# A change to a kernel

A Trainium2 kernel in Tile. Each change is traced through the code before it is run; then its result is given, and at the end why.

## The inputs

From the reference program:

~~~python
D_MODEL = 1024
BATCH = 1
SEQ = 256
DEPTH = 2
N_MIXERS = 2
N_MAMBA = (DEPTH + 1) // 2
N_MOBA = DEPTH // 2
SSM_EXPAND = 2
SSM_D_INNER = SSM_EXPAND * D_MODEL
SSM_HEAD_DIM = 64
SSM_HEADS = SSM_D_INNER // SSM_HEAD_DIM
SSM_GROUPS = 8
SSM_HEADS_PER_GROUP = SSM_HEADS // SSM_GROUPS
SSM_STATE = 128
SSM_CONV = 4
SSM_CHUNK = 256
SSM_CONV_DIM = SSM_D_INNER + 2 * SSM_GROUPS * SSM_STATE
SSM_IN_DIM = SSM_D_INNER + SSM_CONV_DIM + SSM_HEADS
ATTN_HEAD_DIM = 64
ATTN_HEADS = D_MODEL // ATTN_HEAD_DIM
MOBA_BLOCK = 256
MOBA_TOPK = 3
MOBA_Q_CHUNK = 16
ALIBI_MAX_BIAS = 8.0
D_FF = 2816
RMS_EPS = 1e-6
N_CONV_LAYERS = (DEPTH + N_MIXERS - 1) // N_MIXERS
N_NSA_LAYERS = DEPTH // N_MIXERS
CONV_WIDTH = 31
N_HEADS = 16
HEAD_DIM = 64
N_KV = 4
GROUP = N_HEADS // N_KV
ROT_DIM = HEAD_DIM // 4
ROPE_THETA = 500000.0
CMP_LEN = 32
CMP_STRIDE = 16
CMP_HIDDEN = 256
SEL_LEN = 64
SEL_TOPK = 16
WINDOW = 512
Q_BLOCK = 128
FFN_CONV_WIDTH = 3
EPS = 1e-6
PROJ_COLS = sum(PROJ_SIZES)
def setup_inputs(seed=0):
    out = dict(first_inputs(seed))
    for name, value in second_inputs(seed + 1).items():
        if name != "x":
            out[name + "_2"] = value
    return out
def setup_inputs(seed=0):
    import zlib
    import numpy as np
    out = dict(_drawn_inputs(seed))
    spreads = {}
    factors = {'ssm_conv_b': 6.036,
     'ssm_d': 4.882,
     'ssm_norm_w': 2.967,
     'conv_b_pw1_2': 3.838,
     'conv_ln_b_2': 4.021,
     'nsa_q_norm_2': 8.0,
     'nsa_kc_norm_2': 8.0,
     'nsa_ks_norm_2': 8.0,
     'nsa_kw_norm_2': 8.0,
     'nsa_pe_k_2': 8.0,
     'ffn_b_dw_2': 4.318}
    for name, (base, spread) in spreads.items():
        noise = np.random.default_rng([zlib.crc32(name.encode()), seed]).standard_normal(out[name].shape)
        drawn = base * np.exp(spread * noise) if base else spread * noise
        out[name] = __import__('jax').numpy.asarray(drawn.astype(out[name].dtype))
    for name, factor in factors.items():
        out[name] = (out[name] * factor).astype(out[name].dtype)
    return out
~~~

## The kernel

This version passes the check below. Parts that the changes do not touch are left out, as marked.

~~~python
import math
from contextlib import ExitStack
import numpy as np
import concourse.bass as bass
import concourse.tile as tile
from concourse import mybir
F32 = mybir.dt.float32
F32R = mybir.dt.float32r
BF16 = mybir.dt.bfloat16
I32 = mybir.dt.int32
AF = mybir.ActivationFunctionType
ALU = mybir.AluOpType
AX = mybir.AxisListType
PSUM = bass.MemoryType.PSUM
P = 128
T = 256
NT = T // P
D = 1024
KT = D // P
DFF = 2816
NPAIR = DFF // 256
PIECE = 1024
CHUNK = 2 * PIECE
RAW_BUFS = 3
HL_BUFS = 6
EPS = 1e-6
class Weights:
    def __init__(self, K, plan):
# ... lines 29 to 38 stand in the diff
        self.ready = {}
# ... lines 40 to 83 stand in the diff
            self._one()
        r = self.ready.pop(self.nw_get)
# ... lines 86 to 94 stand in the diff
                    fn()
                else:
                    nxt.append((c - 1, fn))
            self.deferred = nxt
    def defer(self, c, fn):
        self.deferred.append((c, fn))
class Kern:
    def __init__(self, tc, ins, ctx):
        self.tc, self.nc, self.ins = tc, tc.nc, ins
        nc = self.nc
        e = ctx.enter_context
        self.const = e(tc.tile_pool(name="const", bufs=1))
        self.raw_p = e(tc.tile_pool(name="raw_p", bufs=RAW_BUFS))
        self.hl_p = e(tc.tile_pool(name="hl_p", bufs=HL_BUFS))
        self.big = e(tc.tile_pool(name="big", bufs=1))
        self.work = e(tc.tile_pool(name="work", bufs=2))
        self.small = e(tc.tile_pool(name="small", bufs=2))
        self.ps_d = e(tc.tile_pool(name="ps_d", bufs=1, space=PSUM))
        self.ps_g = e(tc.tile_pool(name="ps_g", bufs=1, space=PSUM))
        self.ps_t = e(tc.tile_pool(name="ps_t", bufs=2, space=PSUM))
# ... lines 115 to 122 left out
        self.rows = self.mod_ctx.enter_context(tc.tile_pool(name="rows", bufs=2))
# ... lines 124 to 131 left out
        return self.ps_t.tile([P, 512], F32, name="tr", tag="tr")
# ... lines 133 to 139 left out
    def rsqrt(self, w, n=1, mul=1.0):
# ... lines 141 to 149 left out
        for it, ww in enumerate((w, w4[:], w16[:])):
# ... lines 151 to 160 left out
            y2 = self.small.tile([np_, n], F32, name=f"rs_y{it}", tag=f"rs_y{it}_{n}", bufs=(4 if it == 2 else 2))
# ... lines 162 to 173 left out
    def bcast_row(self, name, pool=None, n=D, tag=None):
        t = (pool or self.rows).tile([P, n], F32, name=tag or name, tag=tag or name)
        src = self.ins[name]
        self.nc.gpsimd.dma_start(out=t[:], in_=src.partition_broadcast(P))
        return t
    def mod_start(self, m):
        self.mods[m] = {"acc": {}}
    def mod_piece(self, m, sec, kt, raw):
        nc = self.nc
        st = self.mods.setdefault(m, {})
        if kt == 0:
            acc = self.rows.tile([P, D], F32, name="macc", tag="macc", bufs=1)
            nc.gpsimd.memset(acc[:], 0.0)
            nc.gpsimd.dma_start(out=acc[0:1, :], in_=self.ins["mod_b"][m:m + 1, sec * D:(sec + 1) * D])
            st["acc"] = acc
        acc = st["acc"]
        nc.vector.scalar_tensor_tensor(acc[:], raw, self.c_act[:, kt:kt + 1], acc[:], op0=ALU.mult, op1=ALU.add)
        if kt == KT - 1:
            nm = ("m_a", "m_s", "m_g")[sec]
            row = st[nm] = self.rows.tile([P, D], F32, name=nm, tag=nm, bufs=max(sec, 1))
            if sec == 0:
                nc.gpsimd.dma_start(out=row[:], in_=self.ins["norm_g"][m:m + 1, :].broadcast_to([P, D]))
            def fin(hf, hi, lo):
                s = slice(hf * 512, (hf + 1) * 512)
                ps = self.pst()
                nc.tensor.matmul(ps[:], self.ones_r[:], hi[:], start=True, stop=False)
                nc.tensor.matmul(ps[:], self.ones_r[:], lo[:], start=False, stop=True)
                if sec == 0:
                    nc.vector.scalar_tensor_tensor(row[:, s], ps[:], 1.0, row[:, s], op0=ALU.add, op1=ALU.mult)
                else:
                    nc.scalar.activation(row[:, s], ps[:], AF.Copy,
                                         scale=(0.5 if sec == 2 and m % 3 != 1 else 1.0))
            for hf in range(2):
                s = slice(hf * 512, (hf + 1) * 512)
                hi = self.rows.tile([P, 512], F32R, name="mhi", tag="mhi")
                lo = self.rows.tile([P, 512], F32R, name="mlo", tag="mlo")
                nc.scalar.activation(hi[:], acc[:, s], AF.Copy)
                nc.vector.tensor_tensor(lo[:], acc[:, s], hi[:].bitcast(F32), op=ALU.subtract)
                if m == self.m0 and sec < 2:
                    fin(hf, hi, lo)
                else:
                    self.W.defer(2 + hf, lambda hf=hf, hi=hi, lo=lo: fin(hf, hi, lo))
    def norm_rows(self, t, a_row, s_row, rstd=None):
        nc = self.nc
        xa = self.x[:, t, :]
        if rstd is None:
            rstd = self.row_stats(xa)
        if rstd is False:
            rstd = 1.0
        hs = []
        for hf in range(2):
# ... lines 225 to 227 left out
            if s_row is not None:
                nc.vector.tensor_tensor(h[:], h[:], s_row[:, s], op=ALU.add)
            hs.append(h)
# ... lines 231 to 248 left out
    def resid(self, t, hf, ps, gate_row, scale=None):
        nc = self.nc
        s = slice(hf * 512, (hf + 1) * 512)
        xs = self.x[:, t, s]
        if gate_row is None:
            if scale is None:
                nc.vector.tensor_tensor(xs, ps, xs, op=ALU.add)
            else:
                nc.vector.scalar_tensor_tensor(xs, ps, scale, xs, op0=ALU.mult, op1=ALU.add)
            return
        tmp = self.work.tile([P, 512], F32, name="rtmp", tag="rtmp", bufs=1)
        if scale is None:
            nc.vector.tensor_tensor(tmp[:], ps, gate_row[:, s], op=ALU.mult)
        else:
            nc.vector.scalar_tensor_tensor(tmp[:], ps, scale, gate_row[:, s], op0=ALU.mult, op1=ALU.mult)
        nc.vector.tensor_tensor(xs, tmp[:], xs, op=ALU.add)
    def ffn(self, m, prep, post):
        nc, W = self.nc, self.W
        gate = lambda: self.mods[m]["m_g"]
# ... lines 268 to 273 stand in the diff
            nc.scalar.activation(sg[:], gu[:, 0:256], AF.Silu)
            h = wk.tile([P, 256], F32, name="hid", tag="hid", bufs=3)
            nc.vector.tensor_tensor(h[:], sg[:], gu[:, 256:512], op=ALU.mult)
            return h
        def trans(hs, jp):
            ps = self.pst()
            hi = wk.tile([P, 2, T], F32R, name="hidhi", tag="hidhi")
            lo = wk.tile([P, 2, T], F32R, name="hidlo", tag="hidlo")
            for t in range(NT):
                for q in range(2):
                    self.transpose(ps[:, q * T + t * P: q * T + (t + 1) * P], hs[t][:, q * P:(q + 1) * P])
            f = lambda a: a.rearrange("p a b -> p (a b)")
            nc.scalar.activation(f(hi[:]), ps[:], AF.Copy)
            nc.vector.tensor_tensor(f(lo[:]), ps[:], f(hi[:]).bitcast(F32), op=ALU.subtract)
            hid[jp] = (hi, lo)
        def down(acc, jp, q, piece, ts):
            hi, lo = hid[jp]
            for t in ts:
                for hf in range(2):
# ... lines 293 to 295 left out
                    last = jp == NPAIR - 1 and q == 1
                    self.mm3(acc[t * 2 + hf][:], (hi[:, q, k], lo[:, q, k]), (piece[0][:, s], piece[1][:, s]),
                             first, last)
# ... lines 299 to 304 left out
        for jp in range(NPAIR):
# ... lines 306 to 308 left out
            if skew:
                ps = []
                for t in range(NT):
                    if jp == 0:
                        prep(t)
                    for i in range(4):
                        if t == 0:
                            ps.append(W.get())
# ... lines 317 to 320 left out
            else:
                for i in range(4):
                    pc = W.get()
# ... lines 324 to 331 left out
            elif jp < NPAIR - 1:
                for q in range(2):
                    pc = W.get()
                    down(acc, jp - 1, q, pc, range(NT))
                    W.done()
                trans(hs, jp)
            else:
                pcs = [W.get() for _ in range(2)]
                for q in range(2):
                    down(acc, jp - 1, q, pcs[q], [0])
                trans(hs, jp)
                pcs += [W.get() for _ in range(2)]
                for q in range(2):
                    down(acc, jp, q, pcs[2 + q], [0])
                for hf in range(2):
                    self.resid(0, hf, acc[hf][:], gate())
                post(0)
                for q in range(2):
                    down(acc, jp - 1, q, pcs[q], [1])
                    W.done()
                for q in range(2):
                    down(acc, jp, q, pcs[2 + q], [1])
                    W.done()
# ... lines 355 to 360 stand in the diff
        ctx = ExitStack()
        e = ctx.enter_context
        sb = e(tc_pool(self, "ssm_sb", 1))
        pa = ExitStack()
        wa = pa.enter_context(tc_pool(self, "ssm_a", 2))
        dr = e(self.tc.tile_pool(name="ssm_dr", bufs=1, space=bass.MemoryType.DRAM))
        G, R, HD = 8, 4, 64
        vec = nc.vector
        def small_in(nm, shape, src, bcast=False):
            t = sb.tile(shape, F32, name=nm)
            nc.gpsimd.dma_start(out=t[:], in_=src)
            return t
        cw = small_in("cw", [P, 32, 4], ins["ssm_conv_w"])
        cb = small_in("cb", [P, 32], ins["ssm_conv_b"])
        nw = small_in("nw", [P, 16], ins["ssm_norm_w"])
        vecs = sb.tile([P, 3, 32], F32, name="ssm_vecs")
        nc.gpsimd.dma_start(out=vecs[:].rearrange("p a b -> p (a b)"), in_=ins["ssm_vecs"].broadcast_to([P, 96]))
        tri = small_in("tri3", [P, 3 * P], ins["tri3"])
        x_tok = sb.tile([P, NT, 2048], F32, name="x_tok")
        cbm = sb.tile([P, G, 3 * P], F32, name="cbm")
        dt = sb.tile([P, NT, 32], F32, name="dt")
        acum = sb.tile([P, NT, 32], F32, name="acum")
        acumT = sb.tile([32, T], F32, name="acumT")
        ssq = sb.tile([P, NT, G], F32, name="ssq")
        scr = dr.tile([32, T], F32, name="scr")
        pc = W.get()
# ... lines 387 to 394 left out
        tl = lambda nm: sb.tile([P, NT, 32], F32, name=nm)
# ... lines 396 to 447 left out
        for g in range(G):
            for j in range(4):
                pc = W.get()
# ... lines 451 to 458 left out
                nc.scalar.activation(a[:], ps[:, 0:T], AF.Identity, scale=cw[:, ch, 3:4], bias=cb[:, ch:ch + 1])
# ... lines 460 to 503 left out
        def z_proj(i):
            g2 = [self.psg(0), self.psg(1)]
            for p4 in range(4):
                pc = W.get()
# ... lines 508 to 543 left out
        def y_trans(g):
# ... lines 545 to 549 left out
            for q in range(2):
                hi = wk.tile([P, T], F32R, name="yhi", tag="yhi", bufs=4)
                lo = wk.tile([P, T], F32R, name="ylo", tag="ylo", bufs=4)
# ... lines 553 to 555 left out
                vec.scalar_tensor_tensor(lo[:], src, sc, hi[:].bitcast(F32), op0=ALU.mult, op1=ALU.subtract)
                yT[2 * g + q] = (hi, lo)
        acc = None
        def wout(k, pc, ts):
            hi, lo = yT[k]
            for t in ts:
                for hf in range(2):
                    s = slice(hf * 512, (hf + 1) * 512)
                    tt = slice(t * P, (t + 1) * P)
                    self.mm3(acc[t * 2 + hf][:], (hi[:, tt], lo[:, tt]), (pc[0][:, s], pc[1][:, s]), k == 0, k == 15)
        x_trans(G - 1)
        pa.close()
        wk = e(tc_pool(self, "ssm_b", 2))
        prep_g(0)
        prep_g(1)
        for i in range(4):
# ... lines 572 to 576 left out
            if i < 3:
                prep_g(2 * i + 2)
                prep_g(2 * i + 3)
            if i > 0:
                for k in range(4 * i - 4, 4 * i):
                    wout(k, W.get(), range(NT))
                    W.done()
            y_trans(2 * i)
            y_trans(2 * i + 1)
        w2 = self.small.tile([P, NT], F32, name="yss", tag="yss")
        vec.tensor_reduce(w2[:], ssq[:], axis=AX.X, op=ALU.add)
        vec.tensor_scalar(w2[:], w2[:], float(2048 * EPS), None, op0=ALU.add)
        rstd = self.rsqrt(w2[:], NT, math.sqrt(2048.0))
        pcs = [W.get() for _ in range(4)]
        for t in range(NT):
            for q in range(4):
                wout(12 + q, pcs[q], [t])
                if t == NT - 1:
                    W.done()
# ... lines 596 to 601 stand in the diff
        for qt, sl in enumerate((slice(0, P), slice(P, 3 * P))):
            nc.vector.tensor_tensor_reduce(p[:, sl], bias[:, sl], ps[:, sl], 1.0, 3.0e38, ALU.add, ALU.min,
                                           mn[:, qt:qt + 1])
            nc.scalar.activation(p[:, sl], p[:, sl], AF.Exp, scale=-1.0, bias=mn[:, qt:qt + 1],
                                 accum_out=sm[:, qt:qt + 1])
    def p_trans(self, wk, p, on_act):
        nc = self.nc
        ps = self.pst()
        for b in range(3):
            self.transpose(ps[:, b * P:(b + 1) * P], p[:, b * P:(b + 1) * P])
        pt = wk.tile([P, 3 * P], F32, name="PT", tag="PT", bufs=4)
        if on_act:
            nc.scalar.activation(pt[:], ps[:, 0:3 * P], AF.Copy)
        else:
            nc.vector.tensor_copy(pt[:], ps[:, 0:3 * P])
        return pt
    def pv(self, pt, v0, v1, o0, o1):
        mm = self.nc.tensor.matmul
# ... lines 620 to 622 left out
    def rows_T(self, wk, o, name):
        nc = self.nc
        ps = self.pst()
        for t in range(NT):
            self.transpose(ps[:, t * P:(t + 1) * P], o[:, t, :])
        hi = wk.tile([P, T], F32R, name=name + "h", tag=name + "h", bufs=8)
        lo = wk.tile([P, T], F32R, name=name + "l", tag=name + "l", bufs=8)
        nc.scalar.activation(hi[:], ps[:, 0:T], AF.Copy)
        nc.vector.tensor_tensor(lo[:], ps[:, 0:T], hi[:].bitcast(F32), op=ALU.subtract)
        return hi, lo
    def out_mm(self, acc, kt, last, pc, pair, ts):
        for t in ts:
            tt = slice(t * P, (t + 1) * P)
            for hf in range(2):
                s = slice(hf * 512, (hf + 1) * 512)
                self.mm3(acc[t * 2 + hf][:], (pair[0][:, tt], pair[1][:, tt]), (pc[0][:, s], pc[1][:, s]),
                         kt == 0, kt == last)
    def moba(self, m, go, post):
        nc, W, ins = self.nc, self.W, self.ins
        vec = nc.vector
# ... lines 643 to 648 stand in the diff
        v_tok = sb.tile([P, NT, D], F32, name="v_tok")
        qT, kT, pr, oT, otok = {}, {}, {}, {}, {}
        for t in range(NT):
            go(t)
        def v_proj(i):
            g2 = [self.psg(0), self.psg(1)]
            for p4 in range(4):
                pc = W.get()
                for t in range(NT):
                    for kk in range(2):
                        k = p4 * 2 + kk
                        s = slice(kk * 512, (kk + 1) * 512)
                        self.mm3(g2[t][:], self.hTs(k, t), (pc[0][:, s], pc[1][:, s]), k == 0, k == KT - 1)
                W.done()
            for t in range(NT):
                nc.scalar.activation(v_tok[:, t, i * 512:(i + 1) * 512], g2[t][:], AF.Copy)
        def qk_proj(p):
            for j in range(2):
                pc = W.get()
# ... lines 668 to 679 left out
        def scores(p):
# ... lines 681 to 683 left out
            for e in range(2):
# ... lines 685 to 694 left out
                pr[p].append(pp)
# ... lines 696 to 725 left out
        pcs = []
        for kt in range(4):
            pc = W.get()
            if kt == 0:
                acc = [self.psd(b) for b in range(4)]
            self.out_mm(acc, kt, 7, pc, oT[kt], range(NT))
            W.done()
            if kt == 0:
                attend2(7, *st)
                o_trans(6)
            if kt == 1:
                o_trans(7)
        pcs = [W.get() for _ in range(4)]
        for t in range(NT):
            for q in range(4):
                self.out_mm(acc, 4 + q, 7, pcs[q], oT[4 + q], [t])
                if t == NT - 1:
                    W.done()
# ... lines 744 to 749 stand in the diff
        vec, act = nc.vector, nc.scalar
# ... lines 751 to 756 stand in the diff
        cols = sb.tile([P, 5, KT], F32, name="conf_cols")
        nc.gpsimd.dma_start(out=cols[:], in_=ins["conf_cols"])
        ba, bg, bd, lg, lb = (cols[:, i, :] for i in range(5))
        wd = sb.tile([P, KT, NTAP], F32, name="conf_wd")
        nc.gpsimd.dma_start(out=wd[:], in_=ins["conf_wd"])
        b2 = sb.tile([P, D], F32, name="conf_b2")
        nc.gpsimd.dma_start(out=b2[:], in_=ins["conf_b2"].broadcast_to([P, D]))
        wdh = sb.tile([P, KT, NPE], F32R, name="conf_wdh")
        wdl = sb.tile([P, KT, NPE], F32R, name="conf_wdl")
        vec.tensor_copy(wdh[:], wd[:, :, 0:NPE])
        vec.tensor_tensor(wdl[:], wd[:, :, 0:NPE], wdh[:].bitcast(F32), op=ALU.subtract)
        u_tok = sb.tile([P, NT, D], F32, name="u_tok")
        stats = sb.tile([P, NT, 2, 6], F32, name="bnst")
        for t in range(NT):
            go(t)
        for t in range(NT):
            nc.gpsimd.tensor_tensor(self.x[:, t, :], self.x[:, t, :], b2[:], op=ALU.add)
        st = {}
        def proj(c):
            ps = [self.psd((c % 2) * 2 + j) for j in range(2)]
            for j in (1, 0):
                pc = W.get()
# ... lines 779 to 785 left out
                else:
# ... lines 787 to 791 left out
                    lo = wk.tile([P, PAD + T], F32R, name="ulo", tag="ulo")
                    act.activation(hi[:], u[:], AF.Copy)
                    vec.tensor_tensor(lo[:], u[:], hi[:].bitcast(F32), op=ALU.subtract)
                    st[c] = (u, hi, lo)
# ... lines 796 to 805 left out
        def conv(c):
            u, hi, lo = st.pop(c)
            dh, dl = diag.pop(c)
            ps = self.psg(c % 2)
            for i in range(NPE):
                s = slice(i, i + T)
                self.mm3(ps[:, 0:T], (dh[:, i, :], dl[:, i, :]), (hi[:, s], lo[:, s]), i == 0, i == NPE - 1)
# ... lines 813 to 846 left out
            r = self.rsqrt(w[:])
            for hf in range(2):
                s = u_tok[:, t, hf * 512:(hf + 1) * 512]
                vec.tensor_scalar(s, s, mv[:, 0:1], r, op0=ALU.subtract, op1=ALU.mult)
        for c2 in range(KT // 2):
            ps = self.pst()
            for q in range(2):
                for t in range(NT):
                    c = c2 * 2 + q
                    self.transpose(ps[:, q * T + t * P:q * T + (t + 1) * P], u_tok[:, t, c * P:(c + 1) * P])
            for q in range(2):
                c = c2 * 2 + q
                s32 = wk.tile([P, T], F32, name="s32", tag="sig")
                act.activation(s32[:], ps[:, q * T:(q + 1) * T], AF.Silu, scale=lg[:, c:c + 1], bias=lb[:, c:c + 1])
                hi = sb.tile([P, T], F32R, name=f"shi{c}")
                lo = sb.tile([P, T], F32R, name=f"slo{c}")
                vec.tensor_copy(hi[:], s32[:])
                vec.tensor_tensor(lo[:], s32[:], hi[:].bitcast(F32), op=ALU.subtract)
# ... lines 865 to 870 stand in the diff
        for k in early:
            pc = W.get()
            self.out_mm(acc, k, nk - 1, pc, pairs[k], range(NT))
            W.done()
            if hook:
                hook(k)
        k0 = nk - 4
        pcs = [W.get() for _ in range(4)]
        for t in range(NT):
            for q in range(4):
                self.out_mm(acc, k0 + q, nk - 1, pcs[q], pairs[k0 + q], [t])
                if t == NT - 1:
                    W.done()
            for hf in range(2):
                self.resid(t, hf, acc[t * 2 + hf][:], gate_row)
            post(t)
    def cffn(self, li, prep, post):
        nc, W, ins = self.nc, self.W, self.ins
# ... lines 889 to 894 stand in the diff
        hid = {}
        def evac(gu, t):
            av = wk.tile([P, 512], F32, name="av", tag="av", bufs=3)
            act.activation(av[:], gu[:], AF.Copy, scale=prep.rstd[t])
            return av
        def trans(avs, o):
            ps = self.pst()
            for t in range(NT):
                for q in range(2):
                    self.transpose(ps[:, q * T + t * P:q * T + (t + 1) * P],
                                   avs[t][:, o + q * P:o + (q + 1) * P])
            return ps
        def conv(jp, pa):
            c = wk.tile([P, 2, T], F32, name="cfc", tag="cfc")
            for q in range(2):
                j = 2 * jp + q
                act.activation(c[:, q, :], pa[:, q * T:(q + 1) * T], AF.Identity, scale=cw[:, j, 2:3],
                               bias=cw[:, j, 3:4])
                for sft in (1, 2):
                    vec.scalar_tensor_tensor(c[:, q, sft:], pa[:, q * T:(q + 1) * T - sft], cw[:, j, 2 - sft:3 - sft],
                                             c[:, q, sft:], op0=ALU.mult, op1=ALU.add)
            cf = c[:].rearrange("p a b -> p (a b)")
            act.activation(cf, cf, AF.Silu)
            return cf
        def gate_mul(jp, cf, pv):
            hi = wk.tile([P, 2, T], F32R, name="hidhi", tag="hidhi")
            lo = wk.tile([P, 2, T], F32R, name="hidlo", tag="hidlo")
            f = lambda a: a.rearrange("p a b -> p (a b)")
            vec.tensor_tensor(cf, cf, pv[:], op=ALU.mult)
            act.activation(f(hi[:]), cf, AF.Copy)
# ... lines 925 to 930 stand in the diff
        def down(acc, jp, q, piece, ts):
            hi, lo = hid[jp]
            for t in ts:
                k = slice(t * P, (t + 1) * P)
                for hf in range(2):
                    s = slice(hf * 512, (hf + 1) * 512)
                    self.mm3(acc[t * 2 + hf][:], (hi[:, q, k], lo[:, q, k]), (piece[0][:, s], piece[1][:, s]),
                             jp == 0 and q == 0, jp == NPAIR - 1 and q == 1)
        def gu_mm(gu, piece, i, t):
            for kk in range(2):
                k = i * 2 + kk
                s = slice(kk * 512, (kk + 1) * 512)
                self.mm3(gu[:], self.hTs(k, t), (piece[0][:, s], piece[1][:, s]), k == 0, k == KT - 1)
        acc = None
        for jp in range(NPAIR):
            g = [self.psg(0), self.psg(1)]
            avs = [None] * NT
            if jp == 0 or jp == NPAIR - 1:
                ps = []
                for t in range(NT):
                    if jp == 0:
                        prep.go(t)
                    for i in range(4):
                        if t == 0:
                            ps.append(W.get())
# ... lines 956 to 959 left out
            else:
                for i in range(4):
                    pc = W.get()
# ... lines 963 to 967 left out
            last = jp == NPAIR - 1
            pcs = []
            for q in range(2):
                if jp:
                    pcs.append(W.get())
                    down(acc, jp - 1, q, pcs[q], [0] if last else range(NT))
                    if not last:
# ... lines 975 to 981 left out
            if last:
                pcs += [W.get() for _ in range(2)]
                for t in range(NT):
                    if t:
                        for q in range(2):
                            down(acc, jp - 1, q, pcs[q], [t])
                            W.done()
                    for q in range(2):
                        down(acc, jp, q, pcs[2 + q], [t])
                        if t:
                            W.done()
                    for hf in range(2):
                        self.resid(t, hf, acc[t * 2 + hf][:], gate)
                    post(t)
    def nsa(self, prep, post):
        nc, W, ins = self.nc, self.W, self.ins
        vec, act, pool = nc.vector, nc.scalar, nc.gpsimd
        ctx = ExitStack()
        sb = ctx.enter_context(self.tc.tile_pool(name="nsa_sb", bufs=1))
# ... lines 1001 to 1006 stand in the diff
            t = sb.tile(shape, F32, name=nm)
            n = int(np.prod(shape[1:]))
            flat = t[:] if len(shape) == 2 else t[:].rearrange(
                "p " + " ".join("abc"[:len(shape) - 1]) + " -> p (" + " ".join("abc"[:len(shape) - 1]) + ")")
            pool.dma_start(out=flat, in_=ins[nm].broadcast_to([P, n]) if bcast else ins[nm])
            return t
        pe = load("nsa_pe", [P, 2, 16])
        gr = load("nsa_g", [P, 4, HD], True)
        rope = load("nsa_rope", [P, NT, 2, 16])
        w2 = load("nsa_w2", [P, 4, HD])
        cmask = load("nsa_cmask", [P, NG, NT * HD])
        mask3 = load("nsa_mask3", [P, 3 * P])
        valid = load("nsa_valid", [P, NT])
        vec.tensor_scalar(gr[:, 0, :], gr[:, 0, :], -(HD ** -0.5), None, op0=ALU.mult)
        v_sw = [sb.tile([P, NT, NG * HD], F32, name=f"v_sw{i}") for i in range(2)]
        kT = [sb.tile([P, NG, T], F32, name=f"kT{i}") for i in range(2)]
        qnT = sb.tile([P, 8, T], F32, name="qnT")
        qrT = sb.tile([P, 8, T], F32, name="qrT")
        gt = sb.tile([P, NT, NH * 3], F32, name="gates")
        vc2 = sb.tile([P, HD], F32, name="vc2")
        kcT = sb.tile([P, HD], F32, name="kcT")
# ... lines 1028 to 1030 left out
        def proj(n=512):
            g2 = [self.psg(0), self.psg(1)]
            for p4 in range(4 if n == 512 else 1):
                pc = W.get()
# ... lines 1035 to 1056 left out
        Z = {}
        def make_z(j):
# ... lines 1059 to 1079 left out
            lo = pa.tile([P, 16, HD], F32R, name="zlo", tag="zlo", bufs=1)
# ... lines 1081 to 1083 left out
            vec.tensor_tensor(lo[:].rearrange("p k n -> p (k n)"), zf, hf_.bitcast(F32), op=ALU.subtract)
            Z[j] = (hi, lo)
        u_of = {}
        def mlp1(j):
            g2 = [self.psg(0), self.psg(1)]
            hi, lo = Z.pop(j)
            for i in range(4):
                pc = W.get()
                for kk in range(4):
                    k = i * 4 + kk
                    for o in range(2):
                        s = slice(kk * 256 + o * P, kk * 256 + (o + 1) * P)
                        self.mm3(g2[o][:, 0:HD], (pc[0][:, s], pc[1][:, s]), (hi[:, k, :], lo[:, k, :]),
# ... lines 1097 to 1294 left out
        wk = ctx.enter_context(self.tc.tile_pool(name="nsa_wk", bufs=2))
        acc = None
        pcm = None
        for p in range(8):
            if p % 2 == 0:
                pcm = cmp_scores(p // 2)
            st = attend(p - 1) if p >= 1 else None
            scores(p)
            if p == 1:
                q_trans(1)
            if p % 2 == 0:
                cmp_trans(p // 2, pcm)
            if p >= 2:
                o_trans(p - 2)
            if p >= 1:
                attend2(p - 1, st)
            if p >= 4:
                if p == 4:
                    acc = [self.psd(b) for b in range(4)]
                self.out_mm(acc, p - 4, 7, W.get(), oT[p - 4], range(NT))
                W.done()
        st = attend(7)
        attend2(7, st)
# ... lines 1318 to 1330 stand in the diff
        K = Kern(tc, ins, ctx)
        K.mods = {}
        mcb = lambda m, sec, k0: (lambda raw, i: K.mod_piece(m, sec, k0 + i, raw))
        mod_chunks = []
        ms = [MOD_OF[s] for s in stages if s in MOD_OF]
        K.m0 = ms[0] if ms else -1
        for m in ms:
            for sec in range(3):
# ... lines 1339 to 1345 stand in the diff
            arr = ins["w_" + nm]
# ... lines 1347 to 1354 stand in the diff
            for j, c in enumerate(ws):
                plan.append(c)
                while put < n_mod and put < (j + 1) * n_mod / span:
                    plan.append(mods.pop(0))
                    put += 1
        K.W = W = Weights(K, plan)
        c_col = K.const.tile([P, KT], F32, name="c_col")
        nc.sync.dma_start(out=c_col[:], in_=ins["c"])
        nc.sync.dma_start(out=K.x[:], in_=ins["x"].rearrange("(t p) d -> p t d", p=P))
        K.c_act = K.const.tile([P, KT], F32, name="c_act")
        W.load(RAW_BUFS)
        nc.scalar.activation(K.c_act[:], c_col[:], AF.Silu)
        rs0 = [K.row_stats(K.x[:, t, :]) for t in range(NT)]
        W.fill()
        class Prep:
            def __init__(self, nm, rstd=None):
                self.nm, self.rstd0 = nm, rstd
                self.hr, self.rstd = {}, {}
            def load(self, pool):
                rows = {"conf": ("final_g", "mix_g0"), "cffn0": ("ffn_g0",), "nsa": ("mix_g1",),
                        "cffn1": ("ffn_g1",)}.get(self.nm, ())
                self.rows = []
                for r in rows:
                    t = pool.tile([P, D], F32, name="row_" + r)
                    nc.gpsimd.dma_start(out=t[:], in_=ins[r].broadcast_to([P, D]))
                    self.rows.append(t)
            def pre(self, t):
                x = K.x[:, t, :]
                if self.nm in MOD_OF:
                    md = K.mods[MOD_OF[self.nm]]
                    self.hr[t] = K.norm_rows(t, md["m_a"], md["m_s"], self.rstd0 and self.rstd0[t])
                elif self.nm == "conf":
                    gf, gm = self.rows
                    r1 = K.row_stats(x)
                    nc.vector.scalar_tensor_tensor(x, x, r1, gf[:], op0=ALU.mult, op1=ALU.mult)
                    self.hr[t] = K.norm_rows(t, gm, None, K.row_stats(x))
                else:
                    self.hr[t] = K.norm_rows(t, self.rows[0], None, False)
                    self.rstd[t] = K.row_stats(x)
            __call__ = pre
            def go(self, t):
                K.to_hT(t, self.hr.pop(t))
        class Store:
            def load(self, pool):
                pass
            def __call__(self, t):
                nc.sync.dma_start(out=out[t * P:(t + 1) * P, :], in_=K.x[:, t, :])
        def run_stage(i):
            nm = stages[i]
            pr, nxt = preps[i], (preps[i + 1] if i + 1 < len(stages) else Store())
            if nm.startswith("ffn"):
                K.ffn(MOD_OF[nm], pr.go, nxt)
            elif nm == "ssm":
                K.ssm(MOD_OF[nm], pr.go, nxt)
            elif nm == "moba":
                K.moba(MOD_OF[nm], pr.go, nxt)
            elif nm == "conf":
                K.conformer(pr.go, nxt)
            elif nm.startswith("cffn"):
                K.cffn(int(nm[4:]), pr, nxt)
            elif nm == "nsa":
                K.nsa(pr, nxt)
        preps = [Prep(s, rs0 if i == 0 else None) for i, s in enumerate(stages)]
        preps[0].load(K.const)
        for t in range(NT):
            preps[0](t)
        for i in range(len(stages)):
            if stages[i] not in MOD_OF:
                K.mod_ctx.close()
            run_stage(i)
def seg_cols(nm):
# ... lines 1426 to 1429 left out
    if nm == "moba":
        return [32 * 1024]
    if nm == "conf":
        return [24 * 1024]
    if nm == "nsa":
        return [4 * 1024, 384, 32 * 1024]
def widths(nm):
    out = []
    for tot in seg_cols(nm):
        while tot > 0:
            out.append(min(CHUNK, tot))
            tot -= out[-1]
    return out
def chunked(segs):
    parts = []
    for blocks in segs:
        cat = np.concatenate(blocks, axis=1)
        for o in range(0, cat.shape[1], CHUNK):
            parts.append(np.ascontiguousarray(cat[:, o:o + CHUNK]).ravel())
# ... lines 1449 to 1464 left out
def ssm_blocks(win, wout):
    bl = []
    for g in range(8):
        for c0 in (4096 + g * P, 5120 + g * P, 2048 + 2 * g * P, 2048 + (2 * g + 1) * P):
            bl.append(colblock(win, c0, P))
# ... lines 1470 to 1473 left out
def moba_blocks(wqkv, wout):
    bl = []
    for p in range(8):
        if p % 4 == 0:
            bl.append(colblock(wqkv, 2 * D + (p // 4) * 512, 512))
        bl += [colblock(wqkv, p * P, P), colblock(wqkv, D + p * P, P)]
    return [bl + [wout[k * P:(k + 1) * P] for k in range(8)]]
def prepare(inp, stages):
# ... lines 1482 to 1498 left out
    for nm in stages:
# ... lines 1500 to 1508 left out
        if nm == "moba":
# ... lines 1510 to 1514 left out
        if nm == "conf":
# ... lines 1516 to 1532 left out
        if nm == "nsa":
# ... lines 1534 to 1550 left out
            a["nsa_rope"] = rp.reshape(NT, P, 32).transpose(1, 0, 2).reshape(P, NT * 32)
            a["nsa_w2"] = np.concatenate([inp[n][0].reshape(2, P, 64).transpose(1, 0, 2).reshape(P, P)
                                          for n in ("nsa_ck_w2_2", "nsa_cv_w2_2")], axis=1)
            big = f32(1e30)
            pos = np.arange(T)
            n = np.arange(16)
            ok = (n[None, :] < 15) & (n[None, :] * 16 + 31 <= pos[:, None])
            cm = np.full((T, 4, 4, 16), big, f32)
            for g in range(4):
                cm[:, g, g, :] = np.where(ok, f32(0), big)
            a["nsa_cmask"] = cm.reshape(NT, P, 4, 64).transpose(1, 2, 0, 3).reshape(P, 4 * NT * 64)
            a["nsa_valid"] = (pos >= 31).astype(f32).reshape(NT, P).T
            i = np.arange(P)
            dg = np.where(i[None, :] <= i[:, None], f32(0), big).astype(f32)
            a["nsa_mask3"] = np.concatenate([dg, np.zeros((P, P), f32), dg], axis=1)
    return {k: np.ascontiguousarray(v) for k, v in a.items()}
def build(arrays, stages, manual=True):
    import concourse.bacc as bacc
    nc = bacc.Bacc("TRN2", target_bir_lowering=False, num_devices=1)
# ... lines 1570 to 1576 stand in the diff
        else:
            emit(tc, ins, out, stages)
    return nc
def kernel(**inputs):
    from concourse.bass_utils import run_bass_kernel_spmd
    inp = {k: np.asarray(v) for k, v in inputs.items()}
    arrays = prepare(inp, ORDER)
    nc = build(arrays, ORDER)
    r = run_bass_kernel_spmd(nc, [{f"in_{n}_dram": a for n, a in arrays.items()}], core_ids=[0])
    return r.results[0]["out_0_dram"].reshape(1, T, D)
~~~

## The check

Each version is built for the chip and then run in the instruction-level simulator with its race detector on. The run must end, and the outputs must be finite and agree with the reference within bounds. A version can fail by a data race, a semaphore race, a deadlock, NaN or inf, wrong values, a read of memory that it has not written, or a refusal by the build. The simulator fills memory that was never written with NaN and refuses most reads of bytes that still belong to an earlier tile. Tile gives a tile its slot at its first write; tiles of one tag take their slots in the order in which the code first writes them, while other ready work may be reordered; a deadlock over slots is found when the kernel is built.

## Change 1, to the kernel above

~~~diff
--- before.py
+++ after.py
@@ -29,10 +29,11 @@
         self.K = K
         self.plan = plan
         self.pieces = []
-        for ci, (ap, width, kind) in enumerate(plan):
+        for ci, (ap, width, kind, held) in enumerate(plan):
             offs = list(range(0, width, PIECE))
             for o in offs:
-                self.pieces.append((ci, o, min(PIECE, width - o), kind, o == offs[-1]))
+                self.pieces.append((ci, o, min(PIECE, width - o), kind, held, o == offs[-1]))
+        self.held = [bool(p[4]) for p in self.pieces if p[3] is None]
         self.raw = {}
         self.nload = 0
         self.nproc = 0
@@ -40,44 +41,42 @@
         self.nw_proc = 0
         self.nw_get = 0
         self.nw_done = 0
+        self.in_ring = 0
         self.deferred = []
-        self.mod_cb = None
-        self.total_w = sum(1 for p in self.pieces if p[3] is None)
+        self.held_pool = None
     def load(self, upto):
         K = self.K
         while self.nload < min(upto, len(self.plan)):
-            ap, width, kind = self.plan[self.nload]
+            ap, width, _, _ = self.plan[self.nload]
             t = K.raw_p.tile([P, CHUNK], F32, name="raw", tag="raw")
             K.nc.sync.dma_start(out=t[:, :width], in_=ap)
             self.raw[self.nload] = t
             self.nload += 1
     def _one(self):
         K, nc = self.K, self.K.nc
-        ci, o, w, kind, last = self.pieces[self.nproc]
+        ci, o, w, kind, held, last = self.pieces[self.nproc]
         self.load(ci + 1)
         raw = self.raw[ci]
         if kind is None:
-            hi = K.hl_p.tile([P, PIECE], F32R, name="whi", tag="whi")
-            lo = K.hl_p.tile([P, PIECE], F32R, name="wlo", tag="wlo")
+            pool, sfx, bufs = (self.held_pool, "x", held) if held else (K.hl_p, "", HL_BUFS)
+            hi = pool.tile([P, PIECE], F32R, name="whi", tag="whi" + sfx, bufs=bufs)
+            lo = pool.tile([P, PIECE], F32R, name="wlo", tag="wlo" + sfx, bufs=bufs)
             nc.scalar.activation(hi[:, :w], raw[:, o:o + w], AF.Copy)
             nc.vector.tensor_tensor(lo[:, :w], raw[:, o:o + w], hi[:, :w].bitcast(F32), op=ALU.subtract)
             self.ready[self.nw_proc] = (hi, lo)
             self.nw_proc += 1
+            self.in_ring += not held
         else:
             kind(raw[:, o:o + w], o // PIECE)
         if last:
             del self.raw[ci]
             self.load(ci + 1 + RAW_BUFS)
         self.nproc += 1
-    def fill(self, limit=None):
-        n = 0
+    def fill(self):
         while self.nproc < len(self.pieces):
-            if self.pieces[self.nproc][3] is None:
-                if self.nw_proc - self.nw_done >= HL_BUFS:
-                    break
-                if limit is not None and n >= limit:
-                    break
-                n += 1
+            _, _, _, kind, held, _ = self.pieces[self.nproc]
+            if kind is None and (self.held_pool is None if held else self.in_ring >= HL_BUFS):
+                break
             self._one()
     def get(self):
         while self.nw_get not in self.ready:
@@ -86,9 +85,10 @@
         self.nw_get += 1
         return r
     def done(self, n=1):
-        self.nw_done += n
         for _ in range(n):
-            self.fill(1)
+            self.in_ring -= not self.held[self.nw_done]
+            self.nw_done += 1
+            self.fill()
             nxt = []
             for c, fn in self.deferred:
                 if c <= 0:
@@ -268,6 +268,7 @@
         hid = {}
         pool = self.tc.tile_pool(name=f"ffn{m}", bufs=2)
         wk = pool.__enter__()
+        W.held_pool = wk
         post.load(wk)
         def evac(gu, jp, t):
             sg = wk.tile([P, 256], F32, name="sg", tag="sg")
@@ -355,6 +356,7 @@
                 for hf in range(2):
                     self.resid(1, hf, acc[2 + hf][:], gate())
                 post(1)
+        W.held_pool = None
         pool.__exit__(None, None, None)
     def ssm(self, m, go, post):
         nc, W, ins = self.nc, self.W, self.ins
@@ -596,6 +598,7 @@
             for hf in range(2):
                 self.resid(t, hf, acc[t * 2 + hf][:], self.mods[m]["m_g"], scale=rstd[:, t:t + 1])
             post(t)
+        W.held_pool = None
         ctx.close()
     def softmax_head(self, ps, bias, p, mn, sm):
         nc = self.nc
@@ -643,6 +646,7 @@
         ctx = ExitStack()
         sb = ctx.enter_context(self.tc.tile_pool(name="moba_sb", bufs=1))
         wk = ctx.enter_context(self.tc.tile_pool(name="moba_wk", bufs=2))
+        W.held_pool = sb
         NH, HD = 16, 64
         dist = sb.tile([P, 3 * P], F32, name="dist")
         nc.gpsimd.dma_start(out=dist[:], in_=ins["dist3"])
@@ -744,6 +748,7 @@
             for hf in range(2):
                 self.resid(t, hf, acc[t * 2 + hf][:], self.mods[m]["m_g"])
             post(t)
+        W.held_pool = None
         ctx.close()
     def conformer(self, go, post):
         nc, W, ins = self.nc, self.W, self.ins
@@ -751,6 +756,7 @@
         ctx = ExitStack()
         sb = ctx.enter_context(self.tc.tile_pool(name="conf_sb", bufs=1))
         wk = ctx.enter_context(self.tc.tile_pool(name="conf_wk", bufs=2))
+        W.held_pool = sb
         post.load(sb)
         NTAP, PAD = 31, 30
         NPE = CONF_PE_TAPS
@@ -865,6 +871,7 @@
                 sT[c] = (hi, lo)
         acc = [self.psd(b) for b in range(4)]
         self.out_proj(acc, sT, range(4), None, post)
+        W.held_pool = None
         ctx.close()
     def out_proj(self, acc, pairs, early, gate_row, post, hook=None, nk=KT):
         W = self.W
@@ -889,6 +896,7 @@
         vec, act = nc.vector, nc.scalar
         ctx = ExitStack()
         wk = ctx.enter_context(self.tc.tile_pool(name=f"cffn{li}", bufs=2))
+        W.held_pool = wk
         post.load(wk)
         cw = wk.tile([P, 2 * NPAIR, 4], F32, name="cf_w", bufs=1)
         nc.gpsimd.dma_start(out=cw[:].rearrange("p a b -> p (a b)"), in_=ins["cffn_cols"][li])
@@ -925,6 +933,7 @@
             vec.tensor_tensor(f(lo[:]), cf, f(hi[:]).bitcast(F32), op=ALU.subtract)
             hid[jp] = (hi, lo)
         self.glu_loop(prep, evac, trans, conv, gate_mul, hid, None, post)
+        W.held_pool = None
         ctx.close()
     def glu_loop(self, prep, evac, trans, conv, gate_mul, hid, gate, post):
         W = self.W
@@ -1001,6 +1010,7 @@
         qp = ctx.enter_context(self.tc.tile_pool(name="nsa_q", bufs=2))
         pa_ctx = ExitStack()
         pa = pa_ctx.enter_context(self.tc.tile_pool(name="nsa_a", bufs=2))
+        W.held_pool = sb
         post.load(sb)
         NH, HD, NG = 16, 64, 4
         def load(nm, shape, bcast=False):
@@ -1318,13 +1328,16 @@
         o_trans(6)
         o_trans(7)
         self.out_proj(acc, oT, (), None, post)
+        W.held_pool = None
         ctx.close()
 def tc_pool(K, name, bufs):
     return K.tc.tile_pool(name=name, bufs=bufs)
+HELD = {"ffn0": 4, "ffn1": 4, "ffn2": 4, "ffn3": 4, "moba": 2, "conf": 4, "cffn0": 4, "nsa": 0, "cffn1": 4}
 MOD_SHARE = {"ffn0": 16, "ssm": 12, "ffn1": 12, "ffn2": 13, "moba": 11}
 MOD_OF = {"ffn0": 0, "ssm": 1, "ffn1": 2, "ffn2": 3, "moba": 4, "ffn3": 5}
 ORDER = ["ffn0", "ssm", "ffn1", "ffn2", "moba", "ffn3", "conf", "cffn0", "nsa", "cffn1"]
 CONF_PE_TAPS = 10
+TCARGS = {}
 def emit(tc, ins, out, stages):
     nc = tc.nc
     with ExitStack() as ctx:
@@ -1339,7 +1352,7 @@
                 for k0, n in ((0, 2), (2, 2), (4, 2), (6, 2)):
                     off = ((m * 3 + sec) * KT + k0) * P * D
                     mod_chunks.append((ins["mod_w"][off:off + n * P * D].rearrange("(p c) -> p c", p=P), n * D,
-                                       mcb(m, sec, k0)))
+                                       mcb(m, sec, k0), False))
         plan = mod_chunks[:8]
         mods = mod_chunks[8:]
         for i, nm in enumerate(stages):
@@ -1347,8 +1360,12 @@
             off = 0
             ws = []
             for w in widths(nm):
-                ws.append((arr[off:off + P * w].rearrange("(p c) -> p c", p=P), w, None))
+                ws.append((arr[off:off + P * w].rearrange("(p c) -> p c", p=P), w, None, False))
                 off += P * w
+            n_held = HELD.get(nm, 0)
+            if n_held:
+                k = n_held // 2
+                ws[-k:] = [w[:3] + (n_held,) for w in ws[-k:]]
             n_mod = min(len(mods), MOD_SHARE.get(nm, 0) if i + 1 < len(stages) else len(mods))
             span = len(ws) - 5
             put = 0
@@ -1570,7 +1587,7 @@
     ins = {n: nc.dram_tensor(f"in_{n}_dram", a.shape, mybir.dt.from_np(a.dtype), kind="ExternalInput").ap()
            for n, a in arrays.items()}
     out = nc.dram_tensor("out_0_dram", (T, D), F32, kind="ExternalOutput").ap()
-    with tile.TileContext(nc) as tc:
+    with tile.TileContext(nc, **TCARGS) as tc:
         if manual:
             with tc.manual_schedule():
                 emit(tc, ins, out, stages)
~~~

### Trace

1. The diff, hunk by hunk.
- Plan tuples gain `held`; pieces gain it too; `self.held` is a bool per weight piece.
- `Weights` gains `in_ring` and `held_pool`. `_one` puts held pieces in `held_pool` under tags `whix`/`wlox`, and others in `hl_p`.
- `fill` loses its limit and stops only on a full ring or a missing held pool. `done` lowers `in_ring` for non-held pieces, then fills, then ages `deferred`.
- ffn, moba, conformer, cffn and nsa set `held_pool`; they and ssm clear it at the end.
- `HELD` gives counts. `emit` marks the last `n_held // 2` chunks of a stage. `TCARGS` is an empty dict.

2. Bookkeeping. Does `self.held[self.nw_done]` index the right piece? It is built over pieces with `p[3] is None`, in plan order, and `nw_done` counts the same pieces. Mod tuples carry `False` as a fourth field, and each unpack takes four (plan) or six (pieces). `in_ring += not held` adds 1 or 0. This closes.

3. Held counts. conf has 24·1024 columns, which is 12 full chunks, and moba has 16. ffn needs 8·5632 + 22·1024 = 67584 = 33·2048 columns by its loops, although its `seg_cols` lines are left out. Two chunks are then four pieces: exactly the four `W.get()` of `pcs` in the last pair. With `bufs=4` and four tiles per pool, no held slot is reused. Can a held piece meet `held_pool is None` in `get`? Each stage sets its pool before its first `get`, and `fill` breaks otherwise. This closes too.

4. Space. Held tiles take 4·2·4 KiB = 32 KiB per partition in ffn, conf and cffn, and 16 KiB in moba. The pool sums cannot be formed from the printed lines.

5. What moves in time? Held pieces no longer fill ring slots, so the last four pieces of a stage with four held pieces leave all six ring slots to the next stage. Mod pieces between those next-stage chunks are also run earlier. Question: can a mod piece now overtake the readers of a row in the one-slot tags? `row = st[nm] = self.rows.tile(..., bufs=max(sec, 1))` gives `m_a` and `m_s` one slot and `m_g` two.

6. Where the mods lie. Each m has 3 sections of 4 chunks. The plan starts with 8 (m0 sections 0 and 1). ffn0 takes 16 (m0 section 2, m1), ssm 12 (m2), ffn1 12 (m3), ffn2 13 (m4 and the first chunk of m5 section 0), moba 11 (the rest of m5). For moba, `len(ws)` is 16 and `span` is 11, so `put < (j + 1) * 11 / 11` places one mod after each of chunks 0 to 10. The fourth chunk of m5 section 0, holding kt = 6 and 7, stands after moba chunk 2, that is after moba weight piece 5, the sixth. Six is also the ring size.

7. The end of ffn2 under the new code, jp = 10. The four gate/up pieces are in the ring. The four held pieces do not count, so the other two ring slots hold moba pieces 0 and 1. The dones of the gate/up pieces then run (the exact lines are left out; each piece needs one done for the counts to balance):
- done A: ring 5, moba piece 2.
- done B: moba piece 3, then the mod after chunk 1.
- done C: moba piece 4.
- done D: moba piece 5, ring 6; then the mod pieces kt = 6 and 7, since `fill` breaks only at a weight piece.

At kt = 7 with `sec == 0`, `row` for m5 is a new `m_a` tile, first written by `nc.gpsimd.dma_start(out=row[:], in_=ins["norm_g"]...)`. `m == self.m0` is false, so `self.W.defer(2 + hf, ...)` queues fin with counts 2 and 3. `done` ages them after the fill: 1 and 2 after done D.

8. Who still reads the old `m_a`, that of m4 (moba)? ffn2's `post` is moba's `Prep`, whose `pre` calls `K.norm_rows(t, md["m_a"], md["m_s"], ...)` with `md = K.mods[4]`. The multiplication by `a_row` is in left-out lines 225 to 227, but the row is passed there for each t. `post(0)` and `post(1)` are both later in the code than done D. So the DMA into the new `m_a` needs the single slot, and that slot is released only after the norm of `post(1)`.

9. Is a late DMA by itself fatal? It waits on the gpsimd queue while VectorE runs on, so alone it need not be. The old code had this as well: its last done of ffn2 brought moba piece 5 and the kt = 7 mod before `post(1)`. Its fin was then aged only once and fired in moba, after `post(1)`. The matter hangs on where fin now fires.

10. Fin in the new code. After `post(0)` come four held dones inside the `[1]` loops:
- done E: counts 1 and 2 become 0 and 1.
- done F: `c <= 0` fires fin(0); the other goes to 0.
- done G: fires fin(1).
- done H: nothing more.

Only after these come `self.resid(1, hf, ...)` and `post(1)`. Fin with `sec == 0` issues `nc.vector.scalar_tensor_tensor(row[:, s], ps[:], 1.0, row[:, s], ...)`, which reads `row` and so waits for the gpsimd DMA. That DMA waits for the m4 row's slot, hence for the norm of `post(1)`. `resid(1, ...)` writes `x` with VectorE instructions after fin on the same queue, and the norm of t = 1 reads that `x`. The Trainium skill's PSUM page states that the VectorE queue is strict FIFO, and `tc.manual_schedule()` is entered in `build` with `manual=True`. The wait closes on itself: fin → DMA → slot → norm of t = 1 → resid(1) → behind fin.

11. Could a different schedule of the gate dones avoid it? If they come one per piece without skew, done D is no later in the code, and fin fires no later. The cycle stays.

12. Other borders. In ssm and in ffn2, the fourth mod chunk of section 0 lies near chunk 7, beyond six pieces, so the row of the next norm is safe. After moba no mods remain. `macc` has one slot, but its readers, the `hi`/`lo` splits, are issued at once with kt = 7. Only the ffn2 to moba border closes a cycle.

13. Weighing. The slot cycle on `m_a` follows from counts in printed lines; a space overflow is possible but cannot be summed. The forecast is a deadlock over the `m_a` slot, found while the kernel is built, at the end of ffn2.

Verdict before the run: it deadlocks (chance of passing: 7 in 100).

### Result

The version deadlocked.

~~~text
DeadlockException: Deadlock detected!
Tile m_a_7493 (needed by I-7494, InstDMACopy from kernel.py::195) is waiting for a slot of tag 'm_a' (without tag= or offset=, a tile's tag is its name) of pool 'rows' (bufs=1); all of that tag's slots are held by m_a_6271.
Tile raw_7730 (needed by I-7731, InstDMACopy from kernel.py::52) is waiting for a slot of tag 'raw' (without tag= or offset=, a tile's tag is its name) of pool 'raw_p' (bufs=3); all of that tag's slots are held by raw_7467, raw_7489, raw_7503.
Tile tr_7660 (needed by I-7661, InstMatmult from kernel.py::139) is waiting for a slot of tag 'tr' (without tag= or offset=, a tile's tag is its name) of pool 'ps_t' (bufs=2); all of that tag's slots are held by tr_7592, tr_7602.
If the tiles on a line above must be live at the same time, raise bufs= for their tag or give some of them another tag.
  line 1601, in kernel: nc = build(arrays, ORDER)
  line 1590, in build: with tile.TileContext(nc, **TCARGS) as tc:
~~~

## Trying a fix

Steps 7 to 10 found this fault. In the message, m_a_7493, needed by the DMA I-7494, waits for the one slot of tag 'm_a', held by m_a_6271. These are the m5 and m4 rows. The raw and tr lines are likely stalls behind it. A repair has to put fin after post(1).

~~~diff
--- before.py
+++ after.py
@@ -213,5 +213,5 @@
                     fin(hf, hi, lo)
                 else:
-                    self.W.defer(2 + hf, lambda hf=hf, hi=hi, lo=lo: fin(hf, hi, lo))
+                    self.W.defer((2 if sec else 5) + hf, lambda hf=hf, hi=hi, lo=lo: fin(hf, hi, lo))
     def norm_rows(self, t, a_row, s_row, rstd=None):
         nc = self.nc
~~~

Counts 5 and 6 set at done D stand at 0 and 1 after done H, so fin fires at the first dones of moba, behind post(1). The mhi and mlo slots stay held longer, but the next section ends at least eight dones on. No SBUF is added. The left-out norm lines and the space of the held tiles remain the risks; the count argument outweighs them. Chance of passing: 76 in 100.

The patched version passed the check.

The patched version passed, so the cycle over the slot is gone, though the DMA may still wait for the old row's last reader, and the held tiles fit; it was not run on a chip. The patch cures the fault and keeps the change. "A repair has to put fin after post(1)" is too strong: a second slot for `m_a` would also break the wait, at 4 KiB per partition. The patch delays `fin` for every deferred `sec == 0` row, though one border needed it, and holds `mhi` and `mlo` longer.

## Why change 1 failed

The rule that decides the case is code order on one engine plus strict FIFO, which the Trainium skill's PSUM page gives for the VectorE queue: `fin` must not stand ahead of the work that frees the slot its own DMA waits for. That the build kept the code order here is inferred from `tc.manual_schedule()` and the result.

Before the change, `fill(1)` reached that mod chunk only at ffn2's last done, so its counts were aged once and `fin` fired in moba.

On a chip. The build stops while the instructions are being ordered, so no program exists and nothing reaches a chip.

The trace in hindsight. Steps 7 to 10 decided it. Recounted, the ring of six, the counts 2 and 3 and the two firing dones hold, as do 33, 16 and 12 chunks and the mod sum 72.

Step 3 is false in "Each stage sets its pool before its first `get`": ssm sets none, and `HELD` has no ssm entry, so nothing followed from it.

Step 7 rested on left-out lines for the gate/up dones, and step 8 on left-out lines for the norm's multiplication, so step 13 is too strong in "follows from counts in printed lines". The message confirms the `m_a` slot but not which dones. The pass of the patched version, which only delays `fin`, bears out that the place of `fin` closed the cycle. The space doubt of step 4 is settled too, since the patched version keeps the held tiles.

To carry over. When a change lets a prefetch loop run further ahead, recount where its side work lands: a consumer of a new tile whose slot an old tile still holds must not stand on an in-order queue ahead of the last reader of the old tile, or of work which that reader needs. The write alone may come early, as it did in the version before the change, if neither the reader nor anything that the reader needs stands behind the write on its own queue.
